# A change to a kernel

A Trainium2 kernel in raw Bass. Each change is traced through the code before it is run; then its result is given, and at the end why.

## The inputs

From the reference program:

~~~python
D_MODEL = 1024
BATCH = 1
SEQ = 256
DEPTH = 2
CHUNK = 64
Q_BLOCK = 128
EPS = 1e-6
NEG_INF = -1e30
GM_WIDTH = 512
GM_GROUPS = 4
GM_CH = GM_WIDTH // GM_GROUPS
GM_SPAN = 128
MLA_HEADS = 4
MLA_Q_RANK = 256
MLA_KV_RANK = 128
MLA_NOPE = 128
MLA_ROPE = 64
MLA_V = 128
ROPE_THETA = 10000.0
DIFF_HEADS = 4
DIFF_HEAD = 64
DIFF_V = 2 * DIFF_HEAD
REL_BUCKETS = 32
REL_MAX_DIST = 128
N_BRANCH = 3
BRANCH_WIDTH = 512
FFN_DENSE = 2816
N_EXPERTS = 8
TOP_K = 2
FFN_EXPERT = 3584
N_DENSE = (DEPTH + 1) // 2
N_MOE = DEPTH // 2
A_COLS = 2 * GM_WIDTH
C_Q_COLS = DIFF_HEADS * 2 * DIFF_HEAD
C_K_COLS = DIFF_HEADS * 2 * DIFF_HEAD
C_V_COLS = DIFF_HEADS * DIFF_V
IN_SIZES = (A_COLS, MLA_Q_RANK, MLA_KV_RANK, MLA_ROPE, C_Q_COLS, C_K_COLS, C_V_COLS)
IN_SPLITS = tuple(int(v) for v in np.cumsum(IN_SIZES)[:-1])
IN_WIDTH = int(sum(IN_SIZES))
kernel_name = 'hybrid_gmlp_mla_diffattn_moe_encoder'
~~~

The reference program's inputs, by name, type and shape:

~~~text
x: float32 [1, 256, 1024]
g_mix: float32 [2, 1024]
w_in: float32 [2, 1024, 3008]
gm_ln_g: float32 [2, 512]
gm_ln_b: float32 [2, 512]
gm_w_s: float32 [2, 4, 128, 128]
gm_b_s: float32 [2, 4, 128]
mla_g_cq: float32 [2, 256]
mla_g_ckv: float32 [2, 128]
mla_w_uq: float32 [2, 256, 768]
mla_w_ukv: float32 [2, 128, 1024]
diff_lq1: float32 [2, 64]
diff_lk1: float32 [2, 64]
diff_lq2: float32 [2, 64]
diff_lk2: float32 [2, 64]
diff_g_sub: float32 [2, 128]
rel_bias: float32 [32, 4]
w_gate: float32 [2, 3, 1024, 1024]
b_gate: float32 [2, 3, 1024]
w_branch: float32 [2, 3, 512, 1024]
w_o: float32 [2, 1024, 1024]
g_ffn: float32 [2, 1024]
ffn_w1: float32 [1, 1024, 2816]
ffn_w3: float32 [1, 1024, 2816]
ffn_w2: float32 [1, 2816, 1024]
moe_router: float32 [1, 1024, 8]
moe_w1: float32 [1, 8, 1024, 3584]
moe_w3: float32 [1, 8, 1024, 3584]
moe_w2: float32 [1, 8, 3584, 1024]
g_final: float32 [1024]
~~~

## The kernel

This version passes the check below. Parts that the changes do not touch are left out, as marked.

~~~python
import math
from contextlib import ExitStack
import concourse.bass as bass
from concourse import mybir
F32 = mybir.dt.float32
F32R = mybir.dt.float32r
I32 = mybir.dt.int32
ALU = mybir.AluOpType
ACT = mybir.ActivationFunctionType
AX = mybir.AxisListType
P = 128
TOKENS, D, DEPTH = 256, 1024, 2
NB = TOKENS // P
KD = D // P
# ... lines 15 to 20 left out
HD = 64
QC = NOPE + ROPE
CW = QR + KVR + ROPE
FD, FE, NE = 2816, 3584, 8
# ... lines 25 to 28 left out
SLOT = P
EXTRA = 2 * TOKENS // (SLOT + 1)
SLOTS = NE + EXTRA
# ... lines 32 to 40 left out
ORDER = [(p, m, q) for p, m in ((0, 0), (0, 1), (1, 0), (1, 1), (0, 2), (2, 0), (2, 1), (1, 2), (3, 0), (3, 1), (2, 2), (3, 2))
         for q in range(pair_units(p))]
UNITS = len(ORDER)
assert UNITS == 42 and pair_width(PAIRS - 1) == 512
def unit_end(p, m):
    return max(n for n, (p2, m2, _) in enumerate(ORDER) if (p2, m2) == (p, m))
TURNS = [10, 10, 19, 19, 31, 31, 37]
TAKEN = [14, 14, 23, 23, 35, 35, 40]
GATHERED = 31
# ... lines 50 to 56 stand in the diff
U0, V0 = 0, GM
C0 = 2 * GM
DQ0 = C0 + CW
DK0 = DQ0 + 2 * HEADS * HD
DV0 = DK0 + 2 * HEADS * HD
R_MIX = 0
R_FFN = R_MIX + DEPTH * KD
R_BG = R_FFN + DEPTH * KD
R_CQ = R_BG + DEPTH * 3 * KD
R_CKV = R_CQ + DEPTH * 2
# ... lines 67 to 72 stand in the diff
T_LOW = T_IOTA + SLOT
T_THR = T_LOW + NE * NE
T_EID = T_THR + NM
# ... lines 76 to 83 left out
G_BRS = [11, 12, 14, 15, 16, 17]
G_O = 18
# ... lines 86 to 91 left out
def group_units(g):
    if g >= G_O:
        return [MIX_UNITS - 4 + g - G_O, MIX_UNITS - 2 + g - G_O]
    first = sum(1 if i in G_BRS else 2 for i in range(g))
# ... lines 96 to 107 left out
USES = (
# ... lines 109 to 112 left out
def nth_use(key):
    at = [k for k, _ in USES].index(key)
    bank = USES[at][1]
# ... lines 116 to 118 left out
def encoder(nc, ins, out):
    ctx = ExitStack()
    with ctx:
        arena_bytes = 212480
        base = -(-nc.sbuf_base // 512) * 512
        ctx.enter_context(nc.sbuf_tensor("arena", [P, arena_bytes // 4], F32))
        def at(name, offset, shape, dtype=F32):
            size = 4
            for n in shape[1:]:
                size *= n
            assert offset + size <= arena_bytes, name
            return nc.alloc_sbuf_tensor_at(name, shape, dtype, offset=base + offset)
        place = [0]
        def keep(name, shape, dtype=F32):
            size = 4
            for n in shape[1:]:
                size *= n
            t = at(name, place[0], shape, dtype)
            place[0] += -(-size // 32) * 32
            return t
        X = keep("X", [P, NB, D])
        over_xn = place[0]
        xn = keep("xn", [P, NB, D])
# ... lines 142 to 147 stand in the diff
        tab = keep("tab", [P, T_W])
        pcol = keep("pcol", [P, ROWS])
        bgh = keep("bgh", [P, DEPTH * 3 * KD])
# ... lines 151 to 154 left out
        nss = keep("nss", [P, 5, 2, NB])
        eps = keep("eps", [P, 1])
        warm = keep("warm", [P, 5])
        nvar = keep("nvar", [P, 5, NB])
        nsd = keep("nsd", [P, 5, NB])
        nrs = keep("nrs", [P, 5, NB])
        st = keep("st", [P, 18, 8])
        rt = keep("rt", [P, KD, NE])
# ... lines 163 to 229 left out
        ehi = [w(f"ehi{i}", 8192 * i, [P, 2048], F32R) for i in range(EHI_WORK)]
# ... lines 231 to 236 left out
        eraw = [w(f"eraw{i}", a, [P, 2048]) for i, a in enumerate(at_unit)]
        elo = [w(f"elo{i}", a, [P, 2048], F32R) for i, a in enumerate(at_unit)]
        o += 8192 * (E_GATES + E_MERGED)
        hehi = w("hehi", o, [P, KD, SLOT], F32R)
        helo = w("helo", o + 4096, [P, KD, SLOT], F32R)
        Gm = w("Gm", o + 8192, [P, NB, SLOT])
        Gg = w("Gg", o + 9216, [P, NB, SLOT])
        GT = w("GT", o + 10240, [SLOT, NB, P])
        o += 11264
        ysb = at("ysb", over_h + 8192, [SLOT, D])
        hid = at("hid", over_h + 12288, [SLOT, PAIR])
        eahi = at("eahi", over_mask, [P, 8, SLOT], F32R)
        xs = xn[:, 0, :]
# ... lines 250 to 258 stand in the diff
        rank = keep("rank", [P, NB, NE])
        sel = keep("sel", [P, NB, NE])
        ex = keep("ex", [P, NB, NE])
        lmax = keep("lmax", [P, NB])
# ... lines 263 to 265 left out
        qS = keep("qS", [P, NB, SLOTS + 1])
# ... lines 267 to 290 left out
        big = [ctx.enter_context(nc.psum_tensor(f"big{i}", [P, 2, 512], F32)) for i in range(2)]
        small = ctx.enter_context(nc.psum_tensor("small", [P, 4, 512], F32))
        def sem(name):
            return ctx.enter_context(nc.semaphore(name))
# ... lines 295 to 303 left out
        unit_done = sem("unit_done")
        pair_free = [sem(f"pair_free{i}") for i in range(2)]
# ... lines 306 to 313 left out
        x_ready = sem("x_ready")
        ss_ready = sem("ss_ready")
        var_ready = sem("var_ready")
        sd_ready = sem("sd_ready")
        rs_ready = sem("rs_ready")
        eps_ready = sem("eps_ready")
        xn_ready = [sem(f"xn_ready{b}") for b in range(NB)]
        xg_ready = sem("xg_ready")
        norm_turned = sem("norm_turned")
# ... lines 323 to 355 left out
        fhi_ready = sem("fhi_ready")
        flo_ready = sem("flo_ready")
# ... lines 358 to 368 stand in the diff
        sel_ready = sem("sel_ready")
        pos_done = sem("pos_done")
        routed = sem("routed")
        eraw_in = [sem(f"eraw_in{i}") for i in range(RING)]
        ehi_ready = sem("ehi_ready")
        elo_ready = sem("elo_ready")
# ... lines 375 to 387 left out
        gather_done = sem("gather_done")
        he_ready = sem("he_ready")
# ... lines 390 to 394 left out
        hehi_ready = sem("hehi_ready")
# ... lines 396 to 441 left out
        NU = len(units)
# ... lines 443 to 449 left out
        def turn_tiles(t):
            p, half = divmod(t, 2)
            part = slice(4 * half, 4 * half + 4)
# ... lines 453 to 473 left out
        def _(sp):
            for b in range(NB):
                sp.dma_start(X[:, b, :], ins["x"][0, b * P:(b + 1) * P, :]).then_inc(x_in, 16)
# ... lines 477 to 479 left out
            for u in range(NU):
                src, kt, cols = units[u]
                if u >= RAW:
                    sp.wait_ge(unit_done, u - RAW + 1)
# ... lines 484 to 494 left out
            def load_expert(s, e, first=False):
                for n in range(UNITS):
                    if not first or n >= RING:
                        sp.wait_ge(eunit_done, UNITS * s + (n - RING + 1))
# ... lines 499 to 502 left out
                    elif n == E_GATES + E_MERGED:
                        sp.wait_ge(unit_done, NU)
                    sp.dma_start(unit_view(eraw[n % RING], n), expert_unit(e, n)).then_inc(eraw_in[n % RING], 16)
# ... lines 506 to 515 left out
        def _(pool):
# ... lines 517 to 529 left out
            pool.dma_start(rt[:, :, :], ins["moe_router"][0].rearrange("(k p) e -> p k e", p=P)).then_inc(router_in, 16)
# ... lines 531 to 536 left out
            for b, (c, keys) in enumerate(((0, P), (P, TOKENS))):
                src = bass.AP(skew, TOKENS - 1 - b * P, [[skew_row - 1, P], [width, HEADS], [1, keys]])
                pool.dma_start(bmask[:, :, c:c + keys], src).then_inc(bias_in, 16)
            pool.wait_ge(x_ready, 4)
            pool.memset(zeros[:, :], 0.0).then_inc(zero_ready, 1)
            pool.wait_ge(zero_ready, 1)
            for s in range(SLOTS + 1):
                pool.dma_start(xs_all[SLOT * s:SLOT * s + SLOT, :], zeros[:, :]).then_inc(zeroed, 16)
            for s in range(NE - 1, SLOTS):
                done = y_out if s == NE - 1 else zeroed
                pool.dma_start(y_all[SLOT * s:SLOT * s + SLOT, :], zeros[:, :]).then_inc(done, 16)
            pool.wait_ge(x_ready, 8)
            middle_weights(1)
            pool.wait_ge(mlo_ready, 2 * DEPTH)
# ... lines 551 to 562 stand in the diff
                    pool.indirect_dma_start(xs_all[:, :], bass.IndirectOffsetOnAxis(ap=rowi[:, c, b:b + 1], axis=0),
                                            xn[:, b, :], None).then_inc(scattered, 16)
            pool.wait_ge(scattered, 16 * 2 * NB)
            pool.wait_ge(gather_done, 2)
            def slot_in(s):
                pool.dma_start(xs, xs_all[bass.ds(SLOT * s, SLOT), :]).then_inc(xs_in, 16)
            slot_in(1)
            pool.tensor_tensor(mark[:, :], eps[:, :], eps[:, :], ALU.add).then_inc(marked, 1)
            pool.wait_ge(routed, 1)
            last = pool.value_load(metai[0:1, EXTRA:EXTRA + 1], min_val=NE - 1, max_val=SLOTS - 1)
            with pool.Fori(1, last + 1) as s:
                pool.wait_ge(marked, 2 * s - 1)
                pool.wait_ge(he_ready, 2 * s + 2)
                pool.tensor_tensor(mark[:, :], eps[:, :], eps[:, :], ALU.add).then_inc(marked, 1)
# ... lines 577 to 579 left out
                pool.tensor_tensor(mark[:, :], eps[:, :], eps[:, :], ALU.add).then_inc(marked, 1)
                pool.dma_start(y_all[bass.ds(SLOT * (s - 1), SLOT), :], ysb[:, :]).then_inc(y_out, 16)
            pool.wait_ge(marked, 2 * last + 1)
            pool.wait_ge(y_out, 16 * (last + 1))
            pool.tensor_tensor(mark[:, :], eps[:, :], eps[:, :], ALU.add).then_inc(marked, 1)
            for i in range(2 * NB):
# ... lines 586 to 588 left out
                pool.indirect_dma_start(ysb[:, :], None, y_all[:, :],
                                        bass.IndirectOffsetOnAxis(ap=rowi[:, c, b:b + 1], axis=0)).then_inc(early_in, 16)
                pool.wait_ge(early_in, 16 * (i + 1))
                pool.tensor_scalar(ysb[:, :], ysb[:, :], gch[:, c, b:b + 1], None, ALU.mult).then_inc(early_scaled, 1)
                pool.wait_ge(early_scaled, i + 1)
                pool.tensor_tensor(X[:, b, :], X[:, b, :], ysb[:, :], ALU.add).then_inc(early_added, 1)
# ... lines 595 to 600 stand in the diff
            return ap.rearrange("p a n -> p (a n)")
        @block.scalar
        def _(act):
            split = [0]
            def split_to(n):
                while split[0] <= min(n, NU - 1):
# ... lines 607 to 609 left out
                    if u >= HI:
                        act.wait_ge(unit_done, u - HI + 1)
                    act.activation(whi[u % HI][:, 0:kt, 0:cols], raw[u % RAW][:, 0:kt, 0:cols],
                                   ACT.Copy).then_inc(hi_ready, 1)
                    split[0] += 1
            def norm_stats(n, ready=None, count=0):
                act.activation(warm[:, n:n + 1], eps[:, :], ACT.Sqrt)
                for half in range(2):
                    for b in range(NB):
# ... lines 619 to 622 left out
                        part = slice(512 * half, 512 * half + 512)
                        i = act.activation(xn[:, b, part], X[:, b, part], ACT.Square,
                                           accum_out=nss[:, n, half, b:b + 1])
                i.then_inc(ss_ready, 1)
                act.wait_ge(var_ready, n + 1)
                act.activation(nsd[:, n, :], nvar[:, n, :], ACT.Sqrt, scale=1.0 / D, bias=eps[:, :]).then_inc(sd_ready, 1)
            def norm(n, gain, ready=None, count=0):
                norm_stats(n, ready, count)
                act.wait_ge(rs_ready, n + 1)
                act.activation(xn[:, 1, :], X[:, 1, :], ACT.Copy, scale=nrs[:, n, 1:2]).then_inc(xn_ready[1], 1)
                if n == 0:
                    split_to(0)
                    act.wait_ge(pcol_ready, 1)
                for k in range(KD):
                    q, j = k // 2, k % 2
                    act.wait_ge(norm_turned, 4 * n + q + 1)
                    act.activation(hhi[:, k, :], big[q // 2][:, q % 2, 256 * j:256 * j + 256], ACT.Copy,
                                   scale=pcol[:, gain + k:gain + k + 1]).then_inc(norm_hi, 1)
            def copy_small(l, use, dst, cols=512):
                bank, n = nth_use((l, use))
                act.wait_ge(filled[bank], n)
                act.activation(dst, small[:, bank, 0:cols], ACT.Copy).then_inc(freed[bank], 1)
            def round_small(l, use, dst, ready, scale=1.0):
                bank, n = nth_use((l, use))
                act.wait_ge(filled[bank], n)
                act.activation(dst, small[:, bank, :], ACT.Copy, scale=scale).then_inc(ready, 1)
            def gate(l, i):
                n, half = divmod(i, 2)
                g = G_GATES[i]
                act.wait_ge(unit_done, group_end(l, g))
# ... lines 653 to 658 left out
            def mixer(l):
# ... lines 660 to 665 left out
                act.wait_ge(unit_done, group_end(l, G_DQ))
                act.activation(flat2(qdT[:, :, :]), flat2(big[0][:, :, :]), ACT.Copy).then_inc(qd_ready, 1)
                split_to(u0 + 8)
                act.wait_ge(unit_done, group_end(l, G_C))
                act.activation(csb[:, :, :], big[0][:, :, 0:CW], ACT.Copy).then_inc(c_ready, 1)
                if l == 0:
                    act.wait_ge(dots_ready, 1)
                    act.activation(edots[:, :, :], dots[:, :, :], ACT.Exp).then_inc(edots_ready, 1)
                split_to(u0 + 10)
                act.wait_ge(cvar_ready, l + 1)
                act.activation(st[:, 2, 0:4], st[:, 1, 0:4], ACT.Sqrt).then_inc(csd_ready, 1)
                split_to(u0 + 12)
                act.wait_ge(unit_done, group_end(l, G_V))
                for b in range(NB):
                    i = act.activation(vsb[:, b, :], big[0][:, b, :], ACT.Gelu_apprx_tanh,
                                       accum_out=st[:, 0, b:b + 1])
                i.then_inc(gelu_v, 1)
                split_to(u0 + 14)
                act.wait_ge(unit_done, group_end(l, G_U))
                act.activation(usb[:, :, :], big[1][:, :, :], ACT.Gelu_apprx_tanh).then_inc(gelu_u, 1)
# ... lines 686 to 692 left out
                act.activation(st[:, 0, 6:8], st[:, 0, 2:4], ACT.Sqrt).then_inc(vsd, 1)
                split_to(u0 + 16)
                for j in range(2):
                    act.wait_ge(dmax_ready, 2 * l + j + 1)
                    for i in range(4 * j, 4 * j + 4):
                        for b, (c, keys) in enumerate(BLOCK_COLS):
                            n = 2 * (i % 4) + b
                            e = act.activation(sd[:, i, c:c + keys], sd[:, i, c:c + keys], ACT.Exp,
                                               bias=st[:, 10 + j, n:n + 1], accum_out=st[:, 8 + j, n:n + 1])
# ... lines 702 to 714 left out
                for h in range(HEADS):
                    for b, (c, keys) in enumerate(BLOCK_COLS):
                        n = 2 * h + b
                        e = act.activation(sm[:, h, c:c + keys], sm[:, h, c:c + keys], ACT.Exp,
                                           bias=st[:, 12, n:n + 1], accum_out=st[:, 13, n:n + 1])
# ... lines 720 to 743 left out
                act.activation(st[:, 6, :], st[:, 5, :], ACT.Sqrt).then_inc(odsd, 1)
# ... lines 745 to 753 left out
                for half in range(2):
                    split_to(u0 + 30 + half)
                    act.wait_ge(merged_ready, 4 * l + 3 + half)
                    part = slice(4 * half, 4 * half + 4)
                    act.activation(hhi[:, part, :], merged[:, part, :], ACT.Copy, scale=0.5).then_inc(mhi_ready, 1)
                split_to(u0 + MIX_UNITS)
            def dense():
                norm(1, R_FFN, x_ready, 0)
                for f in range(FSTEPS):
# ... lines 763 to 766 left out
                    act.wait_ge(unit_done, b + 2)
                    act.activation(flat2(fsil[:, 0:nt, :]), flat2(big[0][:, :, :])[:, 0:n], ACT.Silu).then_inc(fsil_ready, 1)
                    split_to(b + 6)
                    act.wait_ge(fh_ready, f + 1)
                    act.activation(fhi[f % 2][:, 0:nt, :], fh[:, 0:nt, :], ACT.Copy).then_inc(fhi_ready, 1)
                split_to(LAYER0_UNITS)
            act.wait_ge(eps_ready, 1)
# ... lines 774 to 782 stand in the diff
                    act.wait_ge(eunit_done, UNITS * s + hi_before(n))
                act.activation(ehi[HI_OF[n]][:, :], eraw[n % RING][:, :], ACT.Copy).then_inc(ehi_ready, 1)
            def gathered(s, i):
                act.wait_ge(gather_done, 2 * s + i + 1)
                act.activation(flat2(hehi[:, 4 * i:4 * i + 4, :]), gather_place(s, i),
                               ACT.Copy).then_inc(hehi_ready, 1)
            def outputs(s, first=False):
                act.wait_ge(eunit_done, UNITS * s + UNITS)
                act.activation(ysb[:, :], flat2(small[0:SLOT, 0:2, :]), ACT.Copy).then_inc(y_ready, 1)
            def turned(s, t):
                act.wait_ge(hid_turned, HE * s + t + 1)
                hi, _ = turn_tiles(t)
# ... lines 795 to 802 stand in the diff
                        act.wait_ge(y_out, 16 * s)
                        outputs(s - 1)
                    for p in range(PAIRS):
                        if n == unit_end(p, 0) + 4:
                            act.wait_ge(eunit_done, UNITS * s + unit_end(p, 0) + 1)
                            if p:
                                act.wait_ge(hid_turned, HE * s + 2 * p)
                            act.activation(hid[:, 0:pair_width(p)], flat2(big[0][0:SLOT, :, :])[:, 0:pair_width(p)],
                                           ACT.Silu).then_inc(sil_done, 1)
                    for t in range(HE):
                        if n == TAKEN[t]:
                            if first and t == HE - 1:
                                act.wait_ge(scattered, 16 * 2 * NB)
                            turned(s, t)
# ... lines 817 to 831 stand in the diff
            with act.Fori(1, last + 1) as s:
                slot(s)
# ... lines 834 to 836 left out
            for b in range(NB):
                act.wait_ge(x_ready, 12 + b + 1)
                act.dma_start(out[0, b * P:(b + 1) * P, :], xn[:, b, :]).then_inc(out_done, 16)
            act.wait_ge(out_done, 16 * NB)
        @block.vector
        def _(dve):
            steps = [0]
            def own(ins):
                steps[0] += 1
                ins.then_inc(dve_step, 1)
                dve.wait_ge(dve_step, steps[0])
            split = [0]
            def split_to(n):
                while split[0] <= min(n, NU - 1):
# ... lines 851 to 853 left out
                    dve.tensor_tensor(wlo[u % RAW][:, 0:kt, 0:cols], raw[u % RAW][:, 0:kt, 0:cols],
                                      whi[u % HI][:, 0:kt, 0:cols].bitcast(F32), ALU.subtract).then_inc(lo_ready, 1)
                    split[0] += 1
            def norm(n, gain=None):
                dve.wait_ge(ss_ready, n + 1)
                dve.tensor_tensor(nvar[:, n, :], nss[:, n, 0, :], nss[:, n, 1, :], ALU.add).then_inc(var_ready, 1)
                dve.wait_ge(sd_ready, n + 1)
                dve.reciprocal(nrs[:, n, :], nsd[:, n, :]).then_inc(rs_ready, 1)
                dve.wait_ge(rs_ready, n + 1)
                if gain is None:
                    return
                dve.tensor_scalar(xn[:, 0, :], X[:, 0, :], nrs[:, n, 0:1], None, ALU.mult).then_inc(xn_ready[0], 1)
                if n == 0:
                    split_to(0)
                for k in range(KD):
                    q, j = k // 2, k % 2
                    if not j:
                        dve.wait_ge(norm_hi, KD * n + k + 2)
                    i = dve.scalar_tensor_tensor(
                        hlo[:, k, :], big[q // 2][:, q % 2, 256 * j:256 * j + 256], pcol[:, gain + k:gain + k + 1],
                        hhi[:, k, :].bitcast(F32), ALU.mult, ALU.subtract)
                    if k % 4 == 3:
                        i.then_inc(pair_free[q // 2], 1)
# ... lines 877 to 880 left out
            def rest_small(l, use, dst, hi, hi_sem, hi_count, scale=1.0):
                bank = wait_filled(l, use)
                dve.wait_ge(hi_sem, hi_count)
                dve.scalar_tensor_tensor(dst, small[:, bank, :], scale, hi.bitcast(F32), ALU.mult,
                                         ALU.subtract).then_inc(freed[bank], 1)
            def negated_max(scores, dst, c, keys):
                return dve.tensor_reduce(dst, scores[:, :, c:c + keys], AX.X, ALU.max, negate=True)
            def rope(x1, x2, cos, sin, t1, t2, out1, out2):
                dve.tensor_tensor(t1, x1, cos, ALU.mult)
                own(dve.tensor_tensor(t2, x2, sin, ALU.mult))
                own(dve.tensor_tensor(out1, t1, t2, ALU.subtract))
# ... lines 892 to 897 left out
            def diff_scores(l, j):
                for i in range(4 * j, 4 * j + 4):
                    bank = wait_filled(l, f"D{i}")
                    dve.scalar_tensor_tensor(sd[:, i, :], small[:, bank, 0:SCORE], DIFF_SCALE, bmask[:, i // 2, :],
                                             ALU.mult, ALU.add).then_inc(freed[bank], 1)
                dve.wait_ge(freed[3], nth_use((l, f"D{4 * j + 3}"))[1])
# ... lines 904 to 909 stand in the diff
                if l == 0:
                    dve.wait_ge(first_in, 16 * FIRST_LOADS)
                    dve.tensor_copy(rb4[:, :, :], bc(rb[:, :], 2, [BUCKETS, HEADS, P])).then_inc(rb4_ready, 1)
                    for i in range(DEPTH):
                        for j in range(2):
                            part = slice(HD * i, HD * i + HD)
                            d = dve.tensor_tensor_reduce(csq[:, i, HD * j:HD * j + HD], lqk[:, 2 * j, part],
                                                         lqk[:, 2 * j + 1, part], 1.0, 0.0, ALU.mult, ALU.add,
# ... lines 918 to 924 left out
                dve.wait_ge(unit_done, group_end(l, G_DK))
                dve.tensor_copy(flat2(kdT[:, :, :]), flat2(big[1][:, :, :])).then_inc(kd_ready, 1)
# ... lines 927 to 947 left out
                dve.wait_ge(unit_done, group_end(l, G_DV))
                dve.tensor_copy(dv[:, :, :], big[1][:, :, :]).then_inc(dv_ready, 1)
# ... lines 950 to 1043 left out
                def branch(i):
# ... lines 1045 to 1047 left out
                    dve.wait_ge(unit_done, group_end(l, g))
# ... lines 1049 to 1052 left out
                    part = slice(4 * half, 4 * half + 4)
# ... lines 1054 to 1081 left out
                for i in range(2, 6):
                    split_to(u0 + last_unit(G_BRS[i]) + 2)
                    branch(i)
                    if i >= 4:
                        half = i - 4
                        part = slice(4 * half, 4 * half + 4)
                        dve.wait_ge(mhi_ready, 2 * l + half + 1)
                        dve.scalar_tensor_tensor(hlo[:, part, :], merged[:, part, :], 0.5, hhi[:, part, :].bitcast(F32),
# ... lines 1090 to 1102 stand in the diff
                        dve.tensor_tensor(part, part, big[g % 2][:, b, :], ALU.add).then_inc(x_ready, 1)
            def dense():
                norm(1, R_FFN)
                for f in range(FSTEPS):
# ... lines 1107 to 1111 left out
                    dve.wait_ge(unit_done, b + 4)
                    dve.wait_ge(fsil_ready, f + 1)
                    dve.tensor_tensor(flat2(fh[:, 0:nt, :]), flat2(fsil[:, 0:nt, :]), flat2(big[1][:, :, :])[:, 0:n],
# ... lines 1115 to 1117 left out
                    dve.tensor_tensor(flo[f % 2][:, 0:nt, :], fh[:, 0:nt, :], fhi[f % 2][:, 0:nt, :].bitcast(F32),
                                      ALU.subtract).then_inc(flo_ready, 1)
                split_to(LAYER0_UNITS)
                for half in range(2):
                    dve.wait_ge(unit_done, LAYER0_UNITS - 1 + half)
                    for b in range(NB):
                        part = X[:, b, 512 * half:512 * half + 512]
                        dve.tensor_tensor(part, part, small[:, 2 * b + half, :], ALU.add).then_inc(x_ready, 1)
            dve.memset(eps[:, :], EPS).then_inc(eps_ready, 1)
# ... lines 1127 to 1131 left out
            own(dve.tensor_copy(pcol[:, :], big[0][:, 0, 0:ROWS]))
            for i in range(DEPTH):
                dve.tensor_scalar(gsub[:, i:i + 1], pcol[:, R_SUB + i:R_SUB + i + 1], 1.0 - lambda_init(i), None, ALU.mult)
            dve.tensor_scalar(bgh[:, :], pcol[:, R_BG:R_BG + DEPTH * 3 * KD], 0.5, None, ALU.mult).then_inc(pcol_ready, 1)
# ... lines 1136 to 1151 stand in the diff
            p1, p2 = (t[:, :, :].rearrange("p b (e f) -> p b e f", e=NE) for t in (pair, pair2))
            dve.tensor_tensor(p1, other, mine, ALU.is_gt)
            own(dve.tensor_tensor(p2, other, mine, ALU.is_equal))
            own(dve.tensor_tensor(p2, p2, low, ALU.mult))
# ... lines 1156 to 1170 stand in the diff
                    i = dve.tensor_scalar(Gg[:, b, :], iota, qS[:, b, bass.ds(s, 1)], gS[:, b, bass.ds(s, 1)],
                                          ALU.is_equal, ALU.mult)
                i.then_inc(gg_ready, 1)
            def gathered(s, i):
                dve.wait_ge(hehi_ready, 2 * s + i + 1)
                dve.tensor_tensor(flat2(helo[:, 4 * i:4 * i + 4, :]), gather_place(s, i),
                                  flat2(hehi[:, 4 * i:4 * i + 4, :]).bitcast(F32), ALU.subtract).then_inc(he_ready, 1)
            def gate_values():
                dve.wait_ge(lexp_ready, 1)
                dve.wait_ge(sel_ready, 1)
                own(dve.tensor_tensor(ex[:, :, :], ex[:, :, :], sel[:, :, :], ALU.mult))
                own(dve.tensor_reduce(lsum[:, :], ex[:, :, :], AX.X, ALU.add))
# ... lines 1183 to 1211 left out
            def destinations():
                places = qS[:, :, 0:NE]
                eid = tab[:, T_EID:T_EID + NE]
                dve.tensor_scalar(row0[:, :], eid, float(SLOT), None, ALU.mult)
                dve.tensor_scalar(shift[:, :], idx[:, :], float(SLOT), float(SLOT * (NE - 1)), ALU.mult, ALU.add)
                own(dve.tensor_scalar(over[:, :, :], places, float(SLOT), None, ALU.is_ge))
                own(dve.tensor_tensor(shift[:, :], shift[:, :], row0[:, :], ALU.subtract))
# ... lines 1219 to 1221 left out
                for c in range(2):
                    own(dve.scalar_tensor_tensor(mine_t[:, :, :], rank[:, :, :], float(c), over[:, :, :],
                                                 ALU.is_equal, ALU.mult))
                    own(dve.tensor_reduce(rowf[:, c, :], mine_t[:, :, :], AX.X, ALU.add))
                    own(dve.scalar_tensor_tensor(mine_t[:, :, :], rank[:, :, :], float(c), gS[:, :, 0:NE],
# ... lines 1227 to 1239 stand in the diff
                dve.tensor_tensor(lo.rearrange("p a n -> p (a n)"), small[:, turn_bank(t), :],
                                  hi.rearrange("p a n -> p (a n)").bitcast(F32), ALU.subtract).then_inc(alo_ready, 1)
            def slot(s, first=False):
                for n in range(UNITS):
                    if not first or n >= EARLY:
                        unit_lo(s, n)
                    if n == 7 and first:
                        gate_values()
                    if n == 13 and first:
                        extra_slots()
                    if n == 19 and first:
                        destinations()
                    if n == 21 and first:
                        extra_places()
                    for p in range(PAIRS):
                        if n == unit_end(p, 1) + 3:
                            dve.wait_ge(eunit_done, UNITS * s + unit_end(p, 1) + 1)
                            dve.wait_ge(sil_done, PAIRS * s + p + 1)
                            cols = slice(0, pair_width(p))
                            dve.tensor_tensor(hid[:, cols], hid[:, cols], flat2(big[1][0:SLOT, :, :])[:, cols],
# ... lines 1260 to 1265 stand in the diff
            slot(0, first=True)
            dve.wait_ge(routed, 1)
            last = dve.value_load(metai[0:1, EXTRA:EXTRA + 1], min_val=NE - 1, max_val=SLOTS - 1)
# ... lines 1269 to 1272 left out
            dve.tensor_copy(GT[:, :, :].rearrange("j b t -> j (b t)"), small[0:SLOT, 2, 0:NB * P]).then_inc(gt_ready, 1)
            dve.wait_ge(early_added, 2 * NB)
            for i in range(4):
                half, b = divmod(i, 2)
                dve.wait_ge(spread_done, i + 1)
                part = X[:, b, 512 * half:512 * half + 512]
                dve.tensor_tensor(part, part, big[half][:, b, :], ALU.add).then_inc(spread_added, 1)
            norm(4)
            dve.wait_ge(fin_in, 16)
            for b in range(NB):
                dve.scalar_tensor_tensor(xn[:, b, :], X[:, b, :], nrs[:, 4, b:b + 1], gfin[:, :], ALU.mult,
                                         ALU.mult).then_inc(x_ready, 1)
        @block.tensor
        def _(pe):
            ident = tab[:, T_ID:T_ID + P]
            def mm3(o, sh, sl, mh, ml, start, stop, **kw):
                pe.matmul(o, sh, mh, start=start, stop=False, **kw)
                pe.matmul(o, sh, ml, start=False, stop=False, **kw)
                return pe.matmul(o, sl, mh, start=False, stop=stop, **kw)
            def token_unit(u, outs, ahi, alo, k0, first, last):
# ... lines 1293 to 1299 left out
                i.then_inc(unit_done, 1)
            def feature_unit(u, pr, ahi, alo, k0, first, last):
# ... lines 1302 to 1309 left out
                i.then_inc(unit_done, 1)
# ... lines 1311 to 1323 left out
            def turn(o, src, n=P):
                return pe.transpose(o, src, ident[0:n, 0:n])
# ... lines 1326 to 1334 left out
            def busy(count, o=small[:, 3, :]):
                for _ in range(count):
                    pe.matmul(o, ident, tab[:, 0:512], start=True, stop=True)
            def norm(n):
                if n == 2:
                    pe.wait_ge(fh_ready, FSTEPS)
                    busy(4, big[1][:, 1, :])
                elif n:
                    wait_out(n // 2, "DT0", "DT1")
                    busy(4)
                for k in range(KD):
                    q, j = k // 2, k % 2
                    for b in range(NB):
                        if k == 0:
                            pe.wait_ge(xn_ready[b], n + 1)
                        i = turn(big[q // 2][:, q % 2, 256 * j + P * b:256 * j + P * b + P], xn[:, b, k * P:k * P + P])
                    if j:
                        i.then_inc(norm_turned, 1)
# ... lines 1353 to 1518 left out
            def dense():
                norm(1)
                for f in range(FSTEPS + 1):
                    if f < FSTEPS:
                        b = ffn_base(f)
                        for m in range(2):
                            if f:
                                pe.wait_ge((fsil_ready, fh_ready)[m], f)
                            for j in range(2):
                                if f == 0 and m == 0:
                                    pe.wait_ge(pair_free[j], 2)
                                feature_unit(b + 2 * m + j, m, hhi, hlo, 4 * j, j == 0, j == 1)
# ... lines 1531 to 1536 left out
            pe.wait_ge(rows_in, 16 * (1 + len(ROW_LOADS)))
            turn(big[0][:, 0, 0:ROWS], prow[:, :], ROWS).then_inc(pcol_turned, 1)
            pe.wait_ge(pcol_ready, 1)
# ... lines 1540 to 1560 stand in the diff
            pe.matmul(small[:, 1, NE:2 * NE], ones[:, :], sel[:, 0, :], start=True, stop=False)
            pe.matmul(small[:, 1, NE:2 * NE], tri, sel[:, 1, :], start=False, stop=True)
            pe.matmul(small[:, 1, 2 * NE:3 * NE], ones[:, :], sel[:, 0, :], start=True, stop=False)
            pe.matmul(small[:, 1, 2 * NE:3 * NE], ones[:, :], sel[:, 1, :], start=False, stop=True).then_inc(pos_done, 1)
# ... lines 1565 to 1579 stand in the diff
                        pe.wait_ge(alo_ready, HE * s + (HE if p == PAIRS - 1 else 2 * p + 1 + q // 2))
                        if n == unit_end(0, 2) - 3 and not first:
# ... lines 1582 to 1584 left out
                    pe.wait_ge(elo_ready, UNITS * s + n + 1)
                    hi, lo = unit_view(ehi[HI_OF[n]], n), unit_view(elo[n % RING], n)
                    for k in range(tiles):
                        t = tiles * q + k
                        if m < 2:
                            for half in range(pair_width(p) // 512):
                                cols = slice(512 * half, 512 * half + 512)
                                i = mm3(big[m][0:SLOT, half, :], hehi[:, t, :], helo[:, t, :], hi[:, k, cols], lo[:, k, cols],
                                        t == 0, t == KD - 1)
# ... lines 1594 to 1600 left out
                    for t in range(HE):
# ... lines 1602 to 1606 left out
                        for k in range(4):
                            c = 512 * (t % 2) + k * P
                            i = turn(small[:, turn_bank(t), SLOT * k:SLOT * k + SLOT], hid[:, c:c + P], SLOT)
                        i.then_inc(hid_turned, 1)
                    if n == GATHERED:
                        pe.wait_ge(xs_in, 16 * (s + 1))
                        for j in range(2):
# ... lines 1614 to 1621 stand in the diff
            slot(0, first=True)
            pe.wait_ge(routed, 1)
            last = pe.value_load(metai[0:1, EXTRA:EXTRA + 1], min_val=NE - 1, max_val=SLOTS - 1)
            with pe.Fori(1, last + 1) as s:
                slot(s)
            pe.wait_ge(he_ready, 2 * last + 4)
            pe.wait_ge(gg_ready, 1)
            for b in range(NB):
                i = turn(small[0:SLOT, 2, b * P:b * P + P], Gg[:, b, :])
# ... lines 1631 to 1682 left out
~~~

## The check

Each version is built for the chip and then run in the instruction-level simulator with its race detector on. The run must end, and the outputs must be finite and agree with the reference within bounds. A version can fail by a data race, a semaphore race, a deadlock, NaN or inf, wrong values, a read of memory that it has not written, or a refusal by the build. The simulator fills memory that was never written with NaN and refuses most reads of bytes that still belong to an earlier tile. The race detector takes semaphore waits and drains, with what follows from them, as order. Queue order serves between TensorE's matmuls and transposes, except in the row-tile case below; on another engine it does not order a compute instruction's write after an earlier compute instruction's read, whatever the distance. It also counts as data races, when nothing orders them, two engines on one PSUM bank and 32-partition quadrant, reads included; two matmuls from different row tiles of one tiling mode into one bank and quadrant; and two Pool instructions in which different Q7 cores both read or both write the same 16 partitions, the cores being counted from each operand's start partition. A wait on an engine's compute instruction covers its earlier compute instructions. Most reads of SBUF or PSUM bytes last written under another tensor's name are refused, padding included.

## Change 1, to the kernel above

~~~diff
--- before.py
+++ after.py
@@ -50,7 +50,7 @@
 HE_TAKEN = [39, 40]
 HE = 2 * PAIRS - 1
 RING, EHI, EHI_WORK = 14, 4, 3
-EARLY = 3
+EARLY = 2
 HI_OF = [n % 4 if n < 36 else (n - 36) % 3 for n in range(UNITS)]
 def hi_before(n):
     return max(m - UNITS * (m >= n) for m in range(UNITS) if HI_OF[m] == HI_OF[n]) + 1
@@ -67,6 +67,7 @@
 R_SUB = R_CKV + DEPTH
 R_BS = R_SUB + DEPTH
 ROWS = R_BS + DEPTH * 4
+G_ROUTE = R_FFN + KD
 T_ID = 0
 T_TRI = T_ID + P
 T_IOTA = T_TRI + P
@@ -142,6 +143,7 @@
         over_h = place[0]
         hhi = keep("hhi", [P, KD, TOKENS], F32R)
         hlo = keep("hlo", [P, KD, TOKENS], F32R)
+        hT = at("hT", over_h, [P, KD, TOKENS])
         over_mask = place[0]
         bmask = keep("bmask", [P, HEADS, SCORE])
         mmask = keep("mmask", [P, SCORE])
@@ -250,9 +252,6 @@
         last_hi = at("last_hi", over_xn + 4096, [P, 4, SLOT], F32R)
         last_lo = at("last_lo", over_xn + 6144, [P, 4, SLOT], F32R)
         place[0] = work + o
-        rhi = keep("rhi", [P, KD, NE], F32R)
-        rlo = keep("rlo", [P, KD, NE], F32R)
-        lgT = keep("lgT", [NE, TOKENS])
         lg = keep("lg", [P, NB, NE])
         pair = keep("pair", [P, NB, NE * NE])
         pair2 = keep("pair2", [P, NB, NE * NE])
@@ -358,11 +357,9 @@
         router_in = sem("router_in")
         moe_in = sem("moe_in")
         fin_in = sem("fin_in")
-        rhi_ready = sem("rhi_ready")
-        rlo_ready = sem("rlo_ready")
+        xt_act = sem("xt_act")
+        xt_dve = sem("xt_dve")
         logits_done = sem("logits_done")
-        lgt_ready = sem("lgt_ready")
-        logits_turned = sem("logits_turned")
         counts_read = sem("counts_read")
         lmax_ready = sem("lmax_ready")
         lexp_ready = sem("lexp_ready")
@@ -551,12 +548,12 @@
             row = ins["g_ffn"][DEPTH - 1:DEPTH, :].to_broadcast([P, D])
             pool.dma_start(gffn[:, :], row).then_inc(moe_in, 16)
             pool.wait_ge(moe_in, 16)
-            pool.wait_ge(norm_turned, 16)
             for b in range(NB):
                 pool.wait_ge(xn_ready[b], 4)
                 pool.tensor_tensor(xn[:, b, :], xn[:, b, :], gffn[:, :], ALU.mult).then_inc(xg_ready, 1)
             row = ins["g_final"].rearrange("(a d) -> a d", a=1).to_broadcast([P, D])
             pool.dma_start(gfin[:, :], row).then_inc(fin_in, 16)
+            pool.wait_ge(xg_ready, NB)
             pool.wait_ge(rows_ready, 1)
             for c in range(2):
                 for b in range(NB):
@@ -595,6 +592,8 @@
         FIRST_LOADS = 2 + 4
         MIX_LOADS = 5
         BLOCK_COLS = ((0, P), (P, TOKENS))
+        def turned_place(k):
+            return small[:, k, 0:256] if k < 4 else big[k // 2 - 2][:, k % 2, 0:256]
         def gather_place(s, i):
             return small[:, 3 - i, :] if isinstance(s, int) and s == 0 else big[i][:, 1, :]
         def flat2(ap):
@@ -774,9 +773,6 @@
             mixer(0)
             dense()
             mixer(1)
-            act.wait_ge(router_in, 16)
-            act.activation(rhi[:, :, :], rt[:, :, :], ACT.Copy).then_inc(rhi_ready, 1)
-            norm(3, R_FFN + KD, x_ready, 8)
             def unit_hi(s, n):
                 act.wait_ge(eraw_in[n % RING], 16 * (UNITS // RING * s + n // RING + 1))
                 if not (isinstance(s, int) and s == 0 and n < EHI):
@@ -795,8 +791,16 @@
                 act.activation(hi.rearrange("p a n -> p (a n)"), small[:, turn_bank(t), :], ACT.Copy).then_inc(ahi_ready, 1)
             def slot(s, first=False):
                 for n in range(UNITS):
+                    if first and n == EHI - 1:
+                        act.wait_ge(logits_done, 1)
                     if first and n == EARLY:
-                        act.wait_ge(logits_done, 1)
+                        act.wait_ge(unit_done, NU)
+                    if first and n == 5:
+                        act.wait_ge(lmax_ready, 1)
+                        for b in range(NB):
+                            i = act.activation(ex[:, b, :], lg[:, b, :], ACT.Exp, bias=lmax[:, b:b + 1],
+                                               scale=nrs[:, 3, b:b + 1])
+                        i.then_inc(lexp_ready, 1)
                     if not first or n >= EARLY:
                         unit_hi(s, n)
                     if n == 3 and not first:
@@ -817,15 +821,32 @@
                     if n in HE_TAKEN:
                         act.wait_ge(eunit_done, UNITS * s + unit_end(PAIRS - 1, 1) + 1)
                         gathered(s + 1, HE_TAKEN.index(n))
-            act.wait_ge(unit_done, NU)
             for n in range(EARLY):
+                act.wait_ge(unit_done, NU - 3 + n)
                 unit_hi(0, n)
-            act.wait_ge(lmax_ready, 1)
+            act.activation(warm[:, 3:4], eps[:, :], ACT.Sqrt)
+            def squares(half):
+                for b in range(NB):
+                    act.wait_ge(x_ready, 8 + 2 * half + b + 1)
+                    part = slice(512 * half, 512 * half + 512)
+                    i = act.activation(xn[:, b, part], X[:, b, part], ACT.Square, accum_out=nss[:, 3, half, b:b + 1])
+                return i
+            squares(0)
+            for k in range(0, KD, 2):
+                act.wait_ge(norm_turned, 12 + k + 1)
+                act.activation(hT[:, k, :], turned_place(k), ACT.Copy,
+                               scale=pcol[:, G_ROUTE + k:G_ROUTE + k + 1]).then_inc(xt_act, 1)
+            squares(1).then_inc(ss_ready, 1)
+            act.wait_ge(var_ready, 4)
+            act.activation(nsd[:, 3, :], nvar[:, 3, :], ACT.Sqrt, scale=1.0 / D, bias=eps[:, :]).then_inc(sd_ready, 1)
+            for i in range(2):
+                act.wait_ge(gather_done, i + 1)
+                for k in range(4 * i, 4 * i + 4):
+                    a = act.activation(hehi[:, k, :], gather_place(0, i)[:, SLOT * (k % 4):SLOT * (k % 4) + SLOT], ACT.Copy,
+                                       scale=pcol[:, G_ROUTE + k:G_ROUTE + k + 1])
+                a.then_inc(hehi_ready, 1)
             for b in range(NB):
-                i = act.activation(ex[:, b, :], lg[:, b, :], ACT.Exp, bias=lmax[:, b:b + 1])
-            i.then_inc(lexp_ready, 1)
-            for i in range(2):
-                gathered(0, i)
+                act.activation(xn[:, b, :], X[:, b, :], ACT.Copy, scale=nrs[:, 3, b:b + 1]).then_inc(xn_ready[b], 1)
             slot(0, first=True)
             act.wait_ge(routed, 1)
             last = act.value_load(metai[0:1, EXTRA:EXTRA + 1], min_val=NE - 1, max_val=SLOTS - 1)
@@ -904,6 +925,10 @@
                 m = st[:, 10 + j, :].rearrange("p (i b) -> p i b", b=2)
                 negated_max(sd[:, 4 * j:4 * j + 4, :], m[:, :, 0], 0, P)
                 negated_max(sd[:, 4 * j:4 * j + 4, :], m[:, :, 1], P, TOKENS).then_inc(dmax_ready, 1)
+            def unit_lo(s, n):
+                dve.wait_ge(ehi_ready, UNITS * s + n + 1)
+                dve.tensor_tensor(elo[n % RING][:, :], eraw[n % RING][:, :],
+                                  ehi[HI_OF[n]][:, :].bitcast(F32), ALU.subtract).then_inc(elo_ready, 1)
             def mixer(l):
                 u0 = l * LAYER0_UNITS
                 norm(2 * l, R_MIX + KD * l)
@@ -1090,13 +1115,12 @@
                                                  ALU.mult, ALU.subtract).then_inc(mlo_ready, 1)
                 split_to(u0 + MIX_UNITS)
                 if l:
-                    dve.wait_ge(rhi_ready, 1)
-                    dve.tensor_tensor(rlo[:, :, :], rt[:, :, :], rhi[:, :, :].bitcast(F32),
-                                      ALU.subtract).then_inc(rlo_ready, 1)
                     dve.memset(ones[:, :], 1.0)
                     dve.memset(qS[:, :, :], -1.0)
                     dve.memset(gS[:, :, :], 0.0)
                 for g in (G_O, G_O + 1):
+                    if l:
+                        unit_lo(0, g - G_O)
                     dve.wait_ge(unit_done, group_end(l, g))
                     for b in range(NB):
                         part = X[:, b, 512 * (g - G_O):512 * (g - G_O) + 512]
@@ -1136,16 +1160,12 @@
             mixer(0)
             dense()
             mixer(1)
-            norm(3, R_FFN + KD)
-            def unit_lo(s, n):
-                dve.wait_ge(ehi_ready, UNITS * s + n + 1)
-                dve.tensor_tensor(elo[n % RING][:, :], eraw[n % RING][:, :],
-                                  ehi[HI_OF[n]][:, :].bitcast(F32), ALU.subtract).then_inc(elo_ready, 1)
-            unit_lo(0, 0)
+            for k in range(1, KD, 2):
+                dve.wait_ge(norm_turned, 12 + k + 1)
+                dve.tensor_scalar(hT[:, k, :], turned_place(k), pcol[:, G_ROUTE + k:G_ROUTE + k + 1], None,
+                                  ALU.mult).then_inc(xt_dve, 1)
             dve.wait_ge(logits_done, 1)
-            dve.tensor_copy(lgT[:, :], small[0:NE, 0, 0:TOKENS]).then_inc(lgt_ready, 1)
-            dve.wait_ge(logits_turned, 1)
-            own(dve.tensor_copy(lg[:, :, :], small[:, 1, 0:NB * NE].rearrange("p (b e) -> p b e", b=NB)))
+            own(dve.tensor_copy(lg[:, :, :], small[:, 0:NB, 0:NE]))
             low = bc(tab[:, T_LOW:T_LOW + NE * NE].rearrange("p (e f) -> p e f", e=NE), 1, [P, NB, NE, NE])
             mine = bc(lg[:, :, :], 3, [P, NB, NE, NE])
             other = bc(lg[:, :, :], 2, [P, NB, NE, NE])
@@ -1156,15 +1176,17 @@
             own(dve.tensor_tensor(p1, p1, p2, ALU.add))
             own(dve.tensor_reduce(rank[:, :, :], p1, AX.X, ALU.add))
             dve.tensor_scalar(sel[:, :, :], rank[:, :, :], 2.0, None, ALU.is_lt).then_inc(sel_ready, 1)
-            dve.tensor_reduce(lmax[:, :], lg[:, :, :], AX.X, ALU.max, negate=True).then_inc(lmax_ready, 1)
+            own(dve.tensor_reduce(lmax[:, :], lg[:, :, :], AX.X, ALU.max, negate=True))
+            norm(3)
+            dve.tensor_tensor(lmax[:, :], lmax[:, :], nrs[:, 3, :], ALU.mult).then_inc(lmax_ready, 1)
             dve.wait_ge(pos_done, 1)
             places = small[:, 1, 0:NB * NE].rearrange("p (b e) -> p b e", b=NB)
             own(dve.scalar_tensor_tensor(pos[:, :, :], places, 1.0, sel[:, :, :], ALU.add, ALU.mult))
             own(dve.tensor_scalar(qS[:, :, 0:NE], pos[:, :, :], -1.0, None, ALU.add))
             iota = tab[:, T_IOTA:T_IOTA + SLOT]
-            def picked(s):
-                for b in range(NB):
-                    i = dve.tensor_scalar(Gm[:, b, :], iota, qS[:, b, bass.ds(s, 1)], None, ALU.is_equal)
+            def picked():
+                for b in range(NB):
+                    i = dve.tensor_scalar(Gm[:, b, :], iota, qS[:, b, 0:1], nrs[:, 3, b:b + 1], ALU.is_equal, ALU.mult)
                 i.then_inc(g_ready, 1)
             def gated(s):
                 for b in range(NB):
@@ -1227,13 +1249,15 @@
                                                  ALU.is_equal, ALU.mult))
                     own(dve.tensor_reduce(gch[:, c, :], mine_t[:, :, :], AX.X, ALU.add))
                 dve.tensor_copy(rowi[:, :, :], rowf[:, :, :]).then_inc(rows_ready, 1)
-            picked(0)
+            picked()
             dve.tensor_copy(counts[:, :], small[:, 1, NB * NE:(NB + 1) * NE]).then_inc(counts_read, 1)
-            unit_lo(0, 1)
             for i in range(2):
-                gathered(0, i)
-            for n in range(2, EARLY):
-                unit_lo(0, n)
+                dve.wait_ge(hehi_ready, i + 1)
+                for k in range(4 * i, 4 * i + 4):
+                    d = dve.scalar_tensor_tensor(helo[:, k, :], gather_place(0, i)[:, SLOT * (k % 4):SLOT * (k % 4) + SLOT],
+                                                 pcol[:, G_ROUTE + k:G_ROUTE + k + 1], hehi[:, k, :].bitcast(F32),
+                                                 ALU.mult, ALU.subtract)
+                d.then_inc(he_ready, 1)
             def turned(s, t):
                 dve.wait_ge(ahi_ready, HE * s + t + 1)
                 hi, lo = turn_tiles(t)
@@ -1260,6 +1284,8 @@
                                               ALU.mult).then_inc(act_done, 1)
                     for t in range(HE):
                         if n == TAKEN[t]:
+                            if first and t == 0:
+                                dve.wait_ge(xg_ready, NB)
                             turned(s, t)
                     if n in HE_TAKEN:
                         gathered(s + 1, HE_TAKEN.index(n))
@@ -1540,21 +1566,22 @@
             mixer(0)
             dense()
             mixer(1)
-            norm(3)
             wait_out(1, *(f"{n}{j}" for n in ("PV", "DT") for j in range(2)))
-            busy(2)
-            for p in range(2):
-                pe.wait_ge(pair_free[p], 4)
-            pe.wait_ge(rlo_ready, 1)
+            busy(3)
+            pe.wait_ge(x_ready, 12)
             for k in range(KD):
-                i = mm3(small[0:NE, 0, 0:TOKENS], rhi[:, k, :], rlo[:, k, :], hhi[:, k, :], hlo[:, k, :],
-                        k == 0, k == KD - 1)
+                for b in range(NB):
+                    i = turn(turned_place(k)[:, P * b:P * b + P], X[:, b, k * P:k * P + P])
+                i.then_inc(norm_turned, 1)
+            pe.wait_ge(router_in, 16)
+            pe.wait_ge(xt_act, 1)
+            pe.wait_ge(xt_dve, 1)
+            for k in range(KD):
+                pe.wait_ge((xt_act, xt_dve)[k % 2], k // 2 + 1)
+                for b in range(NB):
+                    i = pe.matmul(small[:, b, 0:NE], hT[:, k, b * P:b * P + P], rt[:, k, :], start=k == 0, stop=k == KD - 1)
             i.then_inc(logits_done, 1)
-            pe.wait_ge(lgt_ready, 1)
-            for b in range(NB):
-                i = turn(small[:, 1, NE * b:NE * b + NE], lgT[:, b * P:b * P + P], NE)
-            i.then_inc(logits_turned, 1)
-            busy(2)
+            busy(3)
             pe.wait_ge(sel_ready, 1)
             tri = tab[:, T_TRI:T_TRI + P]
             pe.matmul(small[:, 1, 0:NE], tri, sel[:, 0, :], start=True, stop=True)
@@ -1565,15 +1592,15 @@
             def gather(i):
                 for k in range(4):
                     for b in range(NB):
-                        m = pe.matmul(gather_place(0, i)[:, SLOT * k:SLOT * k + SLOT], xn[:, b, (4 * i + k) * P:(4 * i + k + 1) * P],
+                        m = pe.matmul(gather_place(0, i)[:, SLOT * k:SLOT * k + SLOT], X[:, b, (4 * i + k) * P:(4 * i + k + 1) * P],
                                       Gm[:, b, :], start=b == 0, stop=b == NB - 1)
                 m.then_inc(gather_done, 1)
             def slot(s, first=False):
                 for n in range(UNITS):
                     p, m, q = ORDER[n]
                     tiles = unit_view(ehi[HI_OF[n]], n).shape[1]
-                    if n == 0:
-                        pe.wait_ge(he_ready, 2 * s + 2)
+                    if n in (0, 2):
+                        pe.wait_ge(he_ready, 2 * s + 1 + n // 2)
                     if m < 2 and q == 0 and p:
                         pe.wait_ge((sil_done, act_done)[m], PAIRS * s + p)
                     if m == 2:
@@ -1614,8 +1641,7 @@
                             for k in range(4):
                                 i = turn(big[j][:, 1, SLOT * k:SLOT * k + SLOT], xs[:, (4 * j + k) * P:(4 * j + k + 1) * P])
                             i.then_inc(gather_done, 1)
-            busy(1)
-            pe.wait_ge(xg_ready, NB)
+            busy(2)
             pe.wait_ge(g_ready, 1)
             for i in range(2):
                 gather(i)
~~~

### Trace

1. Hunks in order.
- EARLY 3→2; G_ROUTE = R_FFN+KD, a `pcol` column index.
- `hT` F32 at over_h, 8*256*4 = 8192 bytes, exactly the bytes of `hhi`. rhi, rlo and lgT are removed.
- Semaphores: xt_act and xt_dve are added; rhi_ready, rlo_ready, lgt_ready and logits_turned are removed.
- Pool: the norm_turned 16 wait is dropped, and an xg_ready wait is added before the scatter.
- `turned_place(k)`: small banks 0..3, then big[0] halves, then big[1] halves.
- ACT: norm(3) is unrolled, the exp moves to n == 5, the unit_hi waits become NU-3+n, the gather evacuation is scaled by gain, and both xn blocks are written there.
- DVE: unit_lo is moved up, with units 0 and 1 inside mixer(1). Odd hT tiles are written, lg is copied from banks 0 and 1, lmax is scaled by nrs, Gm is scaled by nrs, and helo is rebuilt. An xg_ready wait is added at t == 0.
- PE: X is transposed directly, logits come from fp32 matmuls, gather reads X, and the he_ready wait is split over n = 0 and n = 2.

2. Removed semaphores. Do any waits survive? The rhi, rlo, lgt and logits_turned waits all stand on minus lines. `rt` is now read by PE behind `pe.wait_ge(router_in, 16)`. The removed buffers only free space.

3. norm_turned. PE norm(0..2) gives 4 each, so 12. The new loop gives 13..20. ACT waits 13, 15, 17, 19 for k = 0, 2, 4, 6; DVE waits 14, 16, 18, 20. All meet the matching transpose.

4. hT over hhi. Are the last hhi readers done? DVE's hlo read precedes mlo_ready, which the output matmuls need. Those PE matmuls precede the transposes, and a wait on norm_turned covers them. hT is written whole, tile by tile, before PE reads it: `pe.wait_ge((xt_act, xt_dve)[k % 2], k // 2 + 1)` gives 1,1,2,2,3,3,4,4. `hhi` is not read under its old name later in the printed lines. `ysb` starts at +8192, past hT.

5. Is hT overwritten early? EHI is 4, so `n == EHI - 1` is n = 3, the first use of ehi[3], the one outside the work area. Its placement is left out, but even over hT the logits_done wait orders it after every hT read.

6. PSUM for transposes. Big banks: the DVE output adds read them, and `pe.wait_ge(x_ready, 12)` follows 4+4+4 increments. Small banks: `wait_out` for PV and DT covers the late uses; USES is left out, and the x_ready chain through merged and the output units lies behind it. The logits write small[:,0] and small[:,1] at k = 0; place 0 was read by ACT and place 1 by DVE. Both xt_act ≥ 1 and xt_dve ≥ 1 are awaited before the first matmul, so neither bank is shared. busy(3) on bank 3 follows the xt_dve ≥ 2 wait. The two interleaved logit groups sit in different banks, so one start flag does not clear the other's bits.

7. lg copy. DVE reads banks 0 and 1 after logits_done; PE next writes bank 1 after sel_ready, which is later on DVE behind `own`. Dropping the row factor 1/rms leaves rank unchanged, as it is positive and common to a token's eight logits. Exp gets scale nrs and bias -max*nrs, the correct softmax argument.

8. x_ready and stats. squares(0) waits 9 and 10, squares(1) 11 and 12, matching half-major DVE adds. ss_ready reaches 4, DVE norm(3) waits 4, and var_ready, sd_ready and rs_ready are each 4. norm(4) then finds 5 as before.

9. Does ACT read nrs[:,3] without rs_ready? The block copies to xn have no such wait. They stand after `act.wait_ge(gather_done, i + 1)`; PE reached that through g_ready, incremented by `picked`, which follows DVE's `dve.wait_ge(rs_ready, 4)`. So order holds. The xn rewrite after squares is likewise ordered by var_ready. The exp is behind lmax_ready.

10. xn_ready. DVE and ACT gave 3 each on [0] and [1]; ACT gives the fourth to both, after PE's gather, hence after PE's waits for 3. Pool's wait for 4 cannot be met by anything else. PE no longer reads xn here, so dropping norm_turned 16 loses nothing. The in-place product is followed by xg_ready NB before the scatter.

11. Gather values. X times Gm (nrs at the selected slot), then gain per feature partition on evacuation, equals the old normalised product. Column G_ROUTE+k is layer 1's gain. X is changed by Pool only after the gather_done 2 and xn_ready waits. Gm uses two fp32 pointer scalars from SBUF. helo has one PSUM tensor input and one SBUF one, which is legal.

12. Gather banks. i=0 uses bank 3, i=1 bank 2, and places 3 and 2 were read before logits_done. DVE reads each bank after hehi_ready i+1, so ACT and DVE do not meet in one bank. The DVE counts read is in bank 1, untouched by the gather.

13. he_ready split. For pair 0 each unit has 2 tiles of width 1024: n=0 tiles 0,1; n=1 tiles 2,3; n=2 tiles 4,5. The first he_ready covers tiles 0..3 and the second 4..7. For s ≥ 1, big[0][:,1] is released by 2s+1 before n=0 writes it, while big[1] is first written at n=4, after 2s+2. For s = 5, the waits are 11 and 12.

14. Early unit_hi. Slot counts: groups 0..17 hold 30 units plus 4 outputs, so 34 per mixer; dense is 36, NU = 104. Unit 0 waits unit_done 101, which frees unit 100; unit 1 waits 102, freeing 101. Does ehi[0] overlap a live whi? HI and the whi placement are left out. With a ring four deep and aligned slots, 100%4 = 0 and 101%4 = 1, exactly ehi[0] and ehi[1]. The printed lines do not settle it. ehi[2] waits NU.

15. Cycle check. DVE unit_lo(0,0) waits ehi_ready 1, ACT waits unit 100 on PE, and all weight splits are complete by `split_to(u0 + MIX_UNITS)`. unit_lo(0,1) needs unit 101, independent of the X adds. The SP waits for the first expert loads are partly left out; of those for n below RING, the one printed needs only unit_done NU. In slot 0, ACT n=4 needs eunit_done 1, needing he_ready 1 and elo_ready 1, already given. The exp at n=5 precedes DVE gate_values at n=7, which needs ehi_ready 8 first. No cycle.

16. Removed PE wait on xg_ready. It protected later writes over Pool's operands. hid and ysb lie in hlo; last_hi waits for scattered; the DVE alo writes now wait `xg_ready` at t == 0. gffn's address is left out; the guard sits at the first DVE turned write.

17. Weighing. Counts, banks, values and names close. The riskiest new access is ehi[0] written at unit_done NU-3; it is closed by `act.wait_ge(unit_done, NU - 3 + n)` if the ring is four deep, which the chosen offsets fit. The forecast is a pass, with a data race there as the main alternative.

Verdict before the run: it passes the check (chance of passing: 80 in 100).

### Result

The version passed the check.

## Why change 1 passed

A near version failed with a data race:

~~~text
PsumBankConflict: PSUM bank conflict (core 0): Activation READ(small) and the earlier DVE READ(small) both use PSUM bank 4, partitions 0-31, and nothing orders them: the earlier instruction is DVE instruction #396 and engine Activation is only synchronized with DVE instructions through #395.
[cut]
~~~

From that version to this one:

~~~diff
--- before.py
+++ after.py
@@ -593,4 +593,6 @@
         MIX_LOADS = 5
         BLOCK_COLS = ((0, P), (P, TOKENS))
+        def turned_place(k):
+            return small[:, k, 0:256] if k < 4 else big[k // 2 - 2][:, k % 2, 0:256]
         def gather_place(s, i):
             return small[:, 3 - i, :] if isinstance(s, int) and s == 0 else big[i][:, 1, :]
@@ -832,6 +834,6 @@
             squares(0)
             for k in range(0, KD, 2):
-                act.wait_ge(norm_turned, 12 + k // 2 + 1)
-                act.activation(hT[:, k, :], small[:, k // 2, 0:256], ACT.Copy,
+                act.wait_ge(norm_turned, 12 + k + 1)
+                act.activation(hT[:, k, :], turned_place(k), ACT.Copy,
                                scale=pcol[:, G_ROUTE + k:G_ROUTE + k + 1]).then_inc(xt_act, 1)
             squares(1).then_inc(ss_ready, 1)
@@ -1160,9 +1162,9 @@
             mixer(1)
             for k in range(1, KD, 2):
-                dve.wait_ge(norm_turned, 12 + k // 2 + 1)
-                dve.tensor_scalar(hT[:, k, :], small[:, k // 2, 256:512], pcol[:, G_ROUTE + k:G_ROUTE + k + 1], None,
+                dve.wait_ge(norm_turned, 12 + k + 1)
+                dve.tensor_scalar(hT[:, k, :], turned_place(k), pcol[:, G_ROUTE + k:G_ROUTE + k + 1], None,
                                   ALU.mult).then_inc(xt_dve, 1)
             dve.wait_ge(logits_done, 1)
-            own(dve.tensor_copy(lg[:, :, :], big[0][:, :, 0:NE]))
+            own(dve.tensor_copy(lg[:, :, :], small[:, 0:NB, 0:NE]))
             low = bc(tab[:, T_LOW:T_LOW + NE * NE].rearrange("p (e f) -> p e f", e=NE), 1, [P, NB, NE, NE])
             mine = bc(lg[:, :, :], 3, [P, NB, NE, NE])
@@ -1570,12 +1572,13 @@
             for k in range(KD):
                 for b in range(NB):
-                    i = turn(small[:, k // 2, 256 * (k % 2) + P * b:256 * (k % 2) + P * b + P], X[:, b, k * P:k * P + P])
-                if k % 2:
-                    i.then_inc(norm_turned, 1)
+                    i = turn(turned_place(k)[:, P * b:P * b + P], X[:, b, k * P:k * P + P])
+                i.then_inc(norm_turned, 1)
             pe.wait_ge(router_in, 16)
+            pe.wait_ge(xt_act, 1)
+            pe.wait_ge(xt_dve, 1)
             for k in range(KD):
                 pe.wait_ge((xt_act, xt_dve)[k % 2], k // 2 + 1)
                 for b in range(NB):
-                    i = pe.matmul(big[0][:, b, 0:NE], hT[:, k, b * P:b * P + P], rt[:, k, :], start=k == 0, stop=k == KD - 1)
+                    i = pe.matmul(small[:, b, 0:NE], hT[:, k, b * P:b * P + P], rt[:, k, :], start=k == 0, stop=k == KD - 1)
             i.then_inc(logits_done, 1)
             busy(3)
~~~

The riskiest point is the bank layout of the turned X. ACT evacuates the even k and DVE the odd k, and nothing orders the two engines against each other. `turned_place(k)` gives each of the eight k values its own PSUM bank: small 0 to 3 for k = 0 to 3, then both halves of big[0] and of big[1].

The near version put k and k+1 in one bank. ACT read `small[:, k // 2, 0:256]` and DVE read `small[:, k // 2, 256:512]`, both released by one norm_turned count. Disjoint columns do not help. The message names an Activation READ and a DVE READ of bank 4, which is small's first bank, since the two big tensors hold four. The pair is likely k = 0 against k = 1; the message does not name the lines.

The rule comes from the message, and the Trainium skill's PSUM page agrees: two engines on one bank and quadrant collide, reads included.

With all eight banks in use, the logits must reuse some of them, here small banks 0 and 1. `pe.wait_ge(xt_act, 1)` and `pe.wait_ge(xt_dve, 1)` put ACT's read of bank 0 and DVE's read of bank 1 before the first logit matmul. The second wait matters because the matmul for k = 0, b = 1 already writes bank 1. Dropping it was not run.

On a chip. No chip run of this version is shown, and a pass in the simulator leaves that open.

The trace in hindsight. The forecast was right. Step 6 decided it: "place 0 was read by ACT and place 1 by DVE", with both counts awaited before the logits. Step 1 had listed the eight places, which are distinct banks, but no step drew from this that ACT and DVE never read one bank during the evacuation, and step 17 ranked ehi[0] as the riskiest access instead. Step 14 rested on left-out lines: 36 dense units, NU = 104 and HI are not printed. Step 6 used the left-out USES, step 5 the placement of ehi[3], and step 16 the address of gffn. The pass settles, for the simulator only, that these overlaps do no harm in this run.

To carry over. When the evacuation of turned tiles is split between ScalarE and VectorE, list the PSUM bank that each engine reads for every k. Two unordered reads by two engines of different columns in one bank and quadrant still conflict, and another engine's reuse of such a bank must be ordered after those reads, by semaphore waits or drains and what follows from them.
